# A change to a kernel

A Trainium2 kernel in raw Bass. Each change is traced through the code before it is run; then its result is given, and at the end why.

## The inputs

From the reference program:

~~~python
D_MODEL = 1024
BATCH = 1
SEQ = 256
DEPTH = 1
MEM_LEN = 256
HEAD_DIM = 128
ATTN_HEADS = 6
ATTN_KV_HEADS = 2
ATTN_GROUP = ATTN_HEADS // ATTN_KV_HEADS
WINDOW = 128
BLOCK = 128
ROPE_DIM = HEAD_DIM // 4
ROPE_THETA = 500000.0
LRU_WIDTH = 768
LRU_BLOCKS = 6
LRU_BLOCK_W = LRU_WIDTH // LRU_BLOCKS
CONV_WIDTH = 4
CONV_LEFT = CONV_WIDTH // 2
LRU_C = 8.0
MEM_HEADS = 4
N_BRANCH = 3
PEER_HEADS = 8
PEER_KEYS = 128
PEER_EXPERTS = PEER_KEYS * PEER_KEYS
PEER_QDIM = 256
PEER_HALF = PEER_QDIM // 2
PEER_TOPK = 16
PEER_CHUNK = 128
EPS = 1e-6
NEG_INF = -1e30
ATTN_Q_W = ATTN_HEADS * HEAD_DIM
ATTN_KV_W = ATTN_KV_HEADS * HEAD_DIM
MEM_Q_W = MEM_HEADS * HEAD_DIM
GATE_W = N_BRANCH * D_MODEL
IN_W = ATTN_Q_W + 2 * ATTN_KV_W + 2 * LRU_WIDTH + MEM_Q_W + GATE_W
DEPTH_2 = 2
MIX_WIDTH = 512
N_BRANCH_2 = 4
RET_HEADS = 4
RET_DK = MIX_WIDTH // RET_HEADS
RET_DV = MIX_WIDTH // RET_HEADS
RET_CHUNK = 128
ROPE_BASE = 10000.0
CONV_CH = MIX_WIDTH
CONV_WIDTH_2 = 31
SWA_HEADS = 8
def setup_inputs(seed=0):
    out = dict(first_inputs(seed))
    for name, value in second_inputs(seed + 1).items():
        if name != "x":
            out[name + "_2"] = value
    return out
def setup_inputs(seed=0):
    import zlib
    import numpy as np
    out = dict(_drawn_inputs(seed))
    spreads = {}
    factors = {'attn_sink': 8.0, 'lru_br': 2.734, 'swa_sinks_2': 2.986, 'g_mem': 2.724, 'lru_bi': 2.96}
    for name, (base, spread) in spreads.items():
        noise = np.random.default_rng([zlib.crc32(name.encode()), seed]).standard_normal(out[name].shape)
        drawn = base * np.exp(spread * noise) if base else spread * noise
        out[name] = __import__('jax').numpy.asarray(drawn.astype(out[name].dtype))
    for name, factor in factors.items():
        out[name] = (out[name] * factor).astype(out[name].dtype)
    return out
~~~

## The kernel

This version passes the check below. Parts that the changes do not touch are left out, as marked.

~~~python
import numpy as np
import concourse.bass as bass
from concourse import mybir
ALU = mybir.AluOpType
ACT = mybir.ActivationFunctionType
AXIS_X = mybir.AxisListType.X
F32 = mybir.dt.float32
F32R = mybir.dt.float32r
U32 = mybir.dt.uint32
I32 = mybir.dt.int32
P = 128
TOKENS, D = 256, 1024
TILES = TOKENS // P
KD = D // P
# ... lines 15 to 21 left out
ROPE_DIM, ROPE_THETA = 32, 500000.0
WINDOW = 128
PEER_HEADS, KEYS, TOPK = 8, 128, 16
# ... lines 25 to 34 left out
BRANCH_ORDER = (0, 1, 3, 2)
# ... lines 36 to 74 left out
def shape_constants():
# ... lines 76 to 80 left out
    half = ROPE_DIM // 2
# ... lines 82 to 117 left out
LAYER_CONSTS = ("ret_cos", "ret_sin", "swap2", "decay", "tril", "half_ones")
BIAS_CONSTS = ("bucket", "outside")
def pack(c, names):
    return np.concatenate([c[n] for n in names], axis=1)
# ... lines 122 to 131 stand in the diff
    def __init__(self, hi, lo):
        self.hi, self.lo = hi, lo
    def at(self, f):
        return Pair(f(self.hi), f(self.lo))
class Rounds:
    def __init__(self, k):
        self.k, self.unit, self.stages = k, 0, set()
    def reached(self, key, i):
        return self.unit > self.k.place_of[key, i]
    def run(self, main, sides):
        sides = list(sides)
        for _ in main:
            for s in list(sides):
                if next(s, "end") == "end":
                    sides.remove(s)
        for s in sides:
            for _ in s:
                pass
# ... lines 150 to 152 left out
def pipeline(generators, distance=2):
    waiting, live, rounds = list(generators), [], 0
    while waiting or live:
        if waiting and rounds % distance == 0:
# ... lines 157 to 164 left out
        self.e, self.sem, self.count = engine, k.sem(name), 0
    def then(self, instruction):
        self.count += 1
        instruction.then_inc(self.sem, 1)
        self.e.wait_ge(self.sem, self.count)
class Kernel:
    def __init__(self, nc, dram, out):
        self.nc, self.dram, self.out = nc, dram, out
        self.sems, self.names, self.address = {}, 0, {}
        self.top = (nc.sbuf_base + 63) // 64 * 64
        self.end = nc.sbuf_usable_end
        self.bank = [nc.alloc_psum_tensor(f"stream_bank{i}", [P, 512], F32) for i in range(STREAM_BANKS)]
        self.bank += [nc.alloc_psum_tensor(f"side_bank{i}", [P, 512], F32) for i in range(5)]
        self.free = [self.sem(f"bank_free{i}") for i in range(8)]
        self.uses, self.over, self.bank_of = [0] * 8, {}, {}
# ... lines 180 to 182 left out
        self.tiles()
    def sem(self, name):
        if name not in self.sems:
            self.sems[name] = self.nc.alloc_semaphore(name)
# ... lines 187 to 199 stand in the diff
    def width(self, n):
        return self.plan[n][1].shape[-1]
    def place(self, name, shape, dtype=F32, at=None):
        size = 4 * int(np.prod(shape[1:]))
        size = (size + 31) // 32 * 32
        if at is None:
            at = self.top
            self.top += size
        assert at + size <= self.end, (name, at + size - self.end)
        self.names += 1
        t = self.nc.alloc_sbuf_tensor_at(f"{name}_{self.names}", list(shape), dtype, offset=at)
        self.address[t.name] = at
        return t
    def addr(self, t):
        return self.address[t.name]
    def pair(self, name, shape, at=None):
# ... lines 216 to 232 left out
        self.cols = self.place("cols", [P, COLS_N])
        self.base = base = self.place("base_consts", [P, 2 * P + 1])
        self.ident, self.iota, self.inv_freq = base[:, 0:P], base[:, P:2 * P], base[:, 2 * P:2 * P + 1]
# ... lines 236 to 238 left out
        self.X = self.place("X", [P, TILES, D])
# ... lines 240 to 247 left out
    def mixer_tiles(self, phase):
        self.top = phase
# ... lines 250 to 261 left out
        self.gates = self.place("gates", [P, 24, TOKENS])
        at = self.addr(self.gates)
# ... lines 264 to 272 left out
        self.S = [self.place(f"S{i}", [P, 512]) for i in range(2)]
# ... lines 274 to 277 left out
        self.ang, self.kk = (self.place(n, [P, TOKENS], at=self.addr(self.lru_i) + 1024 * i)
                             for i, n in enumerate(("ang", "kk")))
        self.rope_tmp = self.place("rope_tmp", [P, TOKENS])
        self.x_res = self.place("x_res", [P, TILES, D], at=self.addr(self.qk))
    def peer_tiles(self, phase):
# ... lines 283 to 318 stand in the diff
        widths = {"ret_cos": TOKENS, "ret_sin": TOKENS, "swap2": P, "decay": RET_HEADS * TOKENS, "tril": P, "half_ones": P}
        at, c = 0, {}
        for n in LAYER_CONSTS:
            c[n] = self.lc[:, at:at + widths[n]]
# ... lines 323 to 326 left out
        self.bias = self.place("bias", [P, SWA_HEADS, 2 * P])
# ... lines 328 to 355 left out
        at = self.addr(self.gates2)
# ... lines 357 to 361 left out
STATS = {n: i + 1 for i, n in enumerate(("nm", "nx", "nf", "nl", "n1.0", "n2.0", "n1.1", "n2.1"))}
# ... lines 363 to 366 left out
class Head:
    def __init__(self, k, kind, h, layer=0):
        self.kind, self.h = kind, h
        if kind == "swa":
            self.place = place = h
            c, half = divmod(h, 2)
# ... lines 373 to 414 left out
def pe_program(k):
    nc, pe = k.nc, k.nc.tensor
    mm, U, at = nc.tensor.matmul, k.place_of, Rounds(k)
    unit_mm, tm_mm = k.sem("unit_mm"), k.sem("tm_mm")
    rotation, turn, tm_count = [0, 1, 2], [0], [0]
    k.mm_done = {}
    def take(b, label):
        if k.uses[b]:
            pe.wait_ge(k.free[b], k.uses[b])
        k.uses[b] += 1
        k.over[label] = (k.free[b], k.uses[b])
        k.bank_of[label] = b
        return k.bank[b]
    def mm3(out, l, r, start, stop):
        mm(out, l.hi, r.hi, start=start, stop=False)
        mm(out, l.hi, r.lo, start=False, stop=False)
        return mm(out, l.lo, r.hi, start=False, stop=stop)
# ... lines 432 to 435 left out
    def fm_unit(key, i, rhs, chunks, outs=1, ready=None):
        n = U[key, i]
        w = unit(n)
        bank = take(rotation[turn[0] % len(rotation)], (key, i))
        turn[0] += 1
        for j in range(outs):
            for c in range(chunks):
                if ready is not None:
                    pe.wait_ge(*ready(c))
                a = (j * chunks + c) * P
                last = mm3(bank[:, j * TOKENS:(j + 1) * TOKENS], w.at(lambda t: t[:, a:a + P]),
                           rhs.at(lambda t: t[:, c, :]), c == 0, c == chunks - 1)
        last.then_inc(unit_mm, 1)
        at.unit = n + 1
    def tm_unit(key, i, lhs, first, chunks, width, banks, start, stop, ready=None):
# ... lines 451 to 469 left out
        at.unit = n + 1
    def keep_warm(name):
        bank = take(SIDE + 4, ("warm", name))
        for _ in range(KEEP_WARM):
# ... lines 474 to 495 left out
        bank = take(SIDE + s.place % 2, ("score", s.number))
        for sem, count in ready:
            pe.wait_ge(sem, count)
        for (t, k0, kn), (a, _) in zip(s.segments, s.where):
# ... lines 500 to 505 left out
        bank = take(SIDE + 2, ("turn", s.number))
        pe.wait_ge(k.sem("normed"), s.number + 1)
        for (t, k0, kn), (a, _) in zip(s.segments, s.where):
# ... lines 509 to 513 left out
        bank = take(SIDE + 3, ("head", s.number))
# ... lines 515 to 524 left out
        for half in range(2):
# ... lines 526 to 528 left out
    def mixer():
# ... lines 530 to 532 left out
        for _ in norm_turns(k.m_in, "nm"):
# ... lines 534 to 573 left out
        def rope():
            for c in ROPE_ORDER:
# ... lines 576 to 581 left out
                mm(bank[:, 0:TOKENS], k.swap1, k.qk[:, c, :], start=True, stop=True).then_inc(k.sem("rope_mm"), 1)
# ... lines 583 to 594 left out
        def main():
# ... lines 596 to 611 left out
            for key, n, first, chunks in SPANS:
# ... lines 613 to 618 left out
                part = k.branch.at(lambda t: t[:, first:first + chunks, :])
# ... lines 620 to 625 left out
    def peer():
        keep_warm("nf")
        for _ in norm_turns(k.X, "nf"):
# ... lines 629 to 673 stand in the diff
            pe.wait_ge(k.sem("expert_lo"), j + 1)
            one = ep.at(lambda x: x[:, :].unsqueeze(1))
            tm_unit("peer_v", j, one, 0, 1, 1024, banks, j == 0, j == KEYS - 1)
        keep_warm("nl")
    def layer(l):
        name = lambda s: f"{s}.{l}"
        keep_warm(name("n1"))
        for _ in norm_turns(k.X, name("n1")):
# ... lines 682 to 762 left out
        def retention_head(h):
# ... lines 764 to 770 left out
            scores = k.S2[h % 2]
# ... lines 772 to 867 left out
        for _ in norm_turns(k.X, name("n2")):
# ... lines 869 to 882 left out
def act_program(k):
    nc, act = k.nc, k.nc.scalar
    activation, U, at = nc.scalar.activation, k.place_of, Rounds(k)
    unit_mm, own = k.sem("unit_mm"), Own(k, act, "act_own")
# ... lines 887 to 894 left out
    def advance(key, i):
        n = U[key, i]
        hi(n + AHEAD)
        at.unit = n + 1
        return n
    def evict(key, i, dst, func=ACT.Copy, **kw):
        n = advance(key, i)
        b = k.bank_of[key, i]
        act.wait_ge(unit_mm, n + 1)
        activation(dst, k.bank[b][:, 0:TOKENS], func, **kw).then_inc(k.free[b], 1)
# ... lines 905 to 912 left out
        for (t, h), (sem, count) in ready:
# ... lines 914 to 916 left out
        last.then_inc(k.sem("norm_squares"), 1)
        act.wait_ge(k.sem("norm_sums"), STATS[name])
        activation(r, r, ACT.Sqrt, scale=1.0 / D).then_inc(k.sem("norm_roots"), 1)
# ... lines 920 to 928 left out
    def split_hi(dst, src, sem, scale=1.0):
        activation(dst, src, ACT.Copy, scale=scale).then_inc(k.sem(sem), 1)
# ... lines 931 to 935 left out
        src, scale = (k.bank[b], s.scale) if s.bias is None else (s.S, 1.0)
# ... lines 937 to 960 left out
    def mixer():
# ... lines 962 to 968 left out
        for _ in memory:
# ... lines 970 to 991 left out
        def lru_gates(i):
            j, bank = i % LRU_BATCH, k.bank[SIDE + 4]
            for kind in range(2):
# ... lines 995 to 1001 left out
                for d in range(2):
                    last = activation(dst[:, j, d, :], bank[:, d * TOKENS:(d + 1) * TOKENS], ACT.Tanh, scale=0.5,
                                      bias=hb[:, kind * 12 + d * 6 + i:kind * 12 + d * 6 + i + 1])
# ... lines 1005 to 1040 left out
        def attention():
            while not at.reached("qm", MEM_HEADS - 1) or "rope_tables" not in at.stages:
                yield
            act.wait_ge(unit_mm, U["vm", 3] + 1)
# ... lines 1045 to 1093 left out
    def peer():
        act.wait_ge(*k.over["w_out", 1, 1])
        norm_stats("nf", k.X, [((t, h), k.over["w_out", h, t]) for h in range(2) for t in range(TILES)], k.squares2)
        for _ in norm_hi("nf", "g_ffn", k.h2T):
# ... lines 1098 to 1147 stand in the diff
                expert_hi(j + 2)
            advance("peer_v", j)
        norm_stats("nl", k.X, [((t, h), k.over["peer_v", t, h]) for t in range(TILES) for h in range(2)], k.squares2)
    def layer(l):
        name = lambda s: f"{s}.{l}"
        pieces = [(t, h) for t in range(TILES) for h in range(2)]
        if l == 0:
            ready = [(th, (k.sem("x_final"), i + 1)) for i, th in enumerate(pieces)]
# ... lines 1156 to 1158 left out
        for _ in norm_hi(name("n1"), name("norm1"), k.hT2):
# ... lines 1160 to 1165 left out
        def convolution():
# ... lines 1167 to 1185 left out
            for i in range(KM):
                act.wait_ge(k.sem("conv_normed"), KM * l + i + 1)
                own.then(activation(k.cv[:, i, :], k.cv[:, i, :], ACT.Silu, scale=k.col(name("cln_g"), i),
                                    bias=k.col(name("cln_b"), i)))
# ... lines 1190 to 1327 left out
        for _ in norm_hi(name("n2"), name("norm2"), k.hT2):
# ... lines 1329 to 1345 left out
def dve_program(k):
    nc, dve, V = k.nc, k.nc.vector, k.nc.vector
    U, at, own = k.place_of, Rounds(k), Own(k, dve, "dve_own")
    unit_mm, unit_hi, unit_lo = k.sem("unit_mm"), k.sem("unit_hi"), k.sem("unit_lo_dve")
# ... lines 1350 to 1357 left out
    def advance(key, i):
        n = U[key, i]
        lo(n + AHEAD)
        at.unit = n + 1
        return n
    def norm_sums(name):
        sq, r = k.small(name + "_sq", 2 * TILES), k.small(name + "_r", TILES)
        dve.wait_ge(k.sem("norm_squares"), STATS[name])
# ... lines 1366 to 1390 left out
        bank, label, n = k.bank[SIDE + s.place % 2], ("score", s.number), len(s.where)
# ... lines 1392 to 1423 left out
        for half in range(2):
# ... lines 1425 to 1448 left out
    def mixer():
# ... lines 1450 to 1456 left out
        for _ in memory:
# ... lines 1458 to 1538 left out
        def lru():
            yield from tables()
            for i in range(LRU_BLOCKS):
# ... lines 1542 to 1546 left out
                sums = k.bank[SIDE + 4][:, i % 2 * TOKENS:(i % 2 + 1) * TOKENS]
# ... lines 1548 to 1565 left out
            def add(i):
                c = ROPE_ORDER[i]
                dve.wait_ge(k.sem("rope_mul"), i + 1)
                V.tensor_tensor(k.qk[:, c, :], k.qk[:, c, :], turned(i), ALU.add).then_inc(k.free[SIDE + 2 + i % 2], 1)
# ... lines 1570 to 1590 left out
        def main():
# ... lines 1592 to 1606 left out
            for place, (key, n, first, chunks) in enumerate(SPANS):
                while key not in at.stages:
                    yield
                if place == 0:
                    dve.wait_ge(*k.over["gate", 23])
                outs = 2 if chunks == 4 else 1
                for i in range(KD // outs):
                    advance(key, i)
                    gate = k.gates[:, n * KD + i * outs:n * KD + (i + 1) * outs, :]
# ... lines 1616 to 1619 left out
                    else:
                        dve.wait_ge(unit_mm, U[key, i] + 1)
                        own.then(V.scalar_tensor_tensor(product, gate[:, 0, :], 1.0, product, ALU.add, ALU.mult))
                        V.tensor_tensor(total, total, product, ALU.add).then_inc(k.free[b], 1)
# ... lines 1624 to 1630 left out
    def top16(src, values, places):
        own.then(V.max(values[:, 0:8], src))
        own.then(V.max_index(places[:, 0:8], values[:, 0:8], src))
        own.then(V.match_replace(src, values[:, 0:8], src, -3.0e38))
        own.then(V.max(values[:, 8:16], src))
        own.then(V.max_index(places[:, 8:16], values[:, 8:16], src))
    def peer():
        norm_diag("nf")
        for _ in norm_lo("nf", "g_ffn", k.h2T):
# ... lines 1640 to 1727 stand in the diff
        for t in range(TILES):
            for h in range(2):
                cols = slice(h * 512, (h + 1) * 512)
                V.scalar_tensor_tensor(k.X[:, t, cols], k.X[:, t, cols], r[:, t:t + 1], k.g_final[:, cols], ALU.mult,
                                       ALU.mult).then_inc(k.sem("x_final"), 1)
    def layer(l):
        name = lambda s: f"{s}.{l}"
        norm_diag(name("n1"))
        for _ in norm_lo(name("n1"), name("norm1"), k.hT2):
# ... lines 1737 to 1757 left out
        def convolution():
            bank, mean, var = k.bank[SIDE + 4], k.t2[:, 0, :], k.t2[:, 1, :]
            for i in range(KM):
# ... lines 1761 to 1763 left out
                sums = bank[:, i % 2 * TOKENS:(i % 2 + 1) * TOKENS]
# ... lines 1765 to 1770 left out
                V.scalar_tensor_tensor(k.cv[:, i, :], k.cu[:, i, j:j + TOKENS], w(j), sums, ALU.mult, ALU.add).then_inc(
# ... lines 1772 to 1784 left out
            V.tensor_scalar(var, bank[:, TOKENS:2 * TOKENS], 1.0 / MIX, EPS, ALU.mult, ALU.add).then_inc(k.free[SIDE + 4], 1)
# ... lines 1786 to 1791 left out
            for i in range(KM):
# ... lines 1793 to 1795 left out
                V.tensor_tensor(k.ys.lo[:, 4 + i, :], u, k.ys.hi[:, 4 + i, :], ALU.subtract).then_inc(k.sem("conv_lo"), 1)
# ... lines 1797 to 1828 left out
            def add(c):
                dve.wait_ge(k.sem("rot_mul"), 8 * l + c + 1)
                V.tensor_tensor(k.rqk[:, c, :], k.rqk[:, c, :], turned(c), ALU.add).then_inc(k.free[SIDE + 2 + (c + 1) % 2], 1)
# ... lines 1832 to 1918 left out
        def main():
# ... lines 1920 to 1940 left out
            for place, n in enumerate(BRANCH_ORDER):
# ... lines 1942 to 1945 left out
                for i in range(KD // 2):
# ... lines 1947 to 1951 left out
                    first = BRANCH_ORDER[0] * KD + 2 * i
# ... lines 1953 to 1978 left out
        for _ in norm_lo(name("n2"), name("norm2"), k.hT2):
            pass
        for i in range(KF):
# ... lines 1982 to 1988 left out
            dve.wait_ge(unit_mm, n + 1)
            V.tensor_tensor(u, u, k.bank[k.bank_of[up]][:, 0:TOKENS], ALU.mult).then_inc(k.free[k.bank_of[up]], 1)
# ... lines 1991 to 1998 left out
def pool_program(k):
    nc, pool, G = k.nc, k.nc.gpsimd, k.nc.gpsimd
    U, at, own = k.place_of, Rounds(k), Own(k, pool, "pool_own")
    def lo(n):
# ... lines 2003 to 2006 left out
        G.tensor_tensor(k.unit_lo[s][:, 0:w], k.raw[n % RAW_SLOTS][:, 0:w], k.unit_hi[s][:, 0:w],
                        ALU.subtract).then_inc(k.sem("unit_lo_pool"), 1)
    def advance(key, i):
        n = U[key, i]
        lo(n + AHEAD)
        at.unit = n + 1
# ... lines 2013 to 2017 left out
    def mixer():
# ... lines 2019 to 2024 left out
        def rope():
# ... lines 2026 to 2029 left out
            for i, c in enumerate(ROPE_ORDER):
# ... lines 2031 to 2035 left out
                G.tensor_tensor(k.qk[:, c, :], k.qk[:, c, :], k.rope_c[:, :], ALU.mult).then_inc(k.sem("rope_mul"), 1)
                yield
        def tables():
# ... lines 2039 to 2053 left out
            G.tensor_scalar(c8, c8, -LRU_C / 2, None, ALU.mult).then_inc(k.sem("rates"), 1)
        at.run(units(("km", 4), ("vm", 4), ("va", 2), *MIXER_FM, ("gate", 24), ("p_mem", KD // 2), ("p_attn", KD),
                     ("p_lru", KD)), [tables(), rope()])
        for _ in units(("w_out", 8)):
            pass
# ... lines 2059 to 2074 stand in the diff
        name = lambda s: f"{s}.{l}"
        if l == 0:
            pool.wait_ge(k.sem("landed_layer_consts"), 16)
        pool.wait_ge(k.sem("landed_ws"), 16 * (l + 1))
        for i in range(4):
            cols = slice(i * P, (i + 1) * P)
            last = G.tensor_tensor(k.ws[:, cols], k.ws[:, cols], k.tril, ALU.mult)
        last.then_inc(k.sem("ws_masked"), 1)
        def gating_norm():
            while not at.reached(name("gv"), 3):
                yield
            for t in range(TILES):
# ... lines 2087 to 2092 left out
                G.tensor_tensor(v, v, k.lnb[:, MIX:], ALU.add).then_inc(k.sem("gvn"), 1)
# ... lines 2094 to 2098 left out
        def retention():
            for c in range(8):
# ... lines 2101 to 2103 left out
                G.tensor_tensor(k.rqk[:, c, :], k.rqk[:, c, :], k.ret_cos, ALU.mult).then_inc(k.sem("rot_mul"), 1)
# ... lines 2105 to 2111 left out
        for _ in units((name("w_out"), 8)):
# ... lines 2113 to 2116 left out
        for _ in units((name("ffn_out"), KF)):
# ... lines 2118 to 2122 left out
def sp_program(k):
    nc, sp, a, U = k.nc, k.nc.sync, k.dram, k.place_of
    dma = nc.sync.dma_start
    def load(n):
        if n >= RAW_SLOTS:
            sp.wait_ge(*k.lo_ready[n - RAW_SLOTS])
        dma(k.raw[n % RAW_SLOTS][:, 0:k.width(n)], k.plan[n][1]).then_inc(k.sem(f"landed_raw{n % RAW_SLOTS}"), 16)
    loaded = [0]
    def load_until(n):
        while loaded[0] < n:
            load(loaded[0])
            loaded[0] += 1
    def fetch(dst, src, landed):
        dma(dst, src).then_inc(k.sem(landed), 16)
# ... lines 2137 to 2149 left out
    load_until(U["p_attn", 0] + 6)
    sp.wait_ge(k.sem("pv"), HEADS_MIXER)
    fetch(k.x_res[:, :, :], a["x"], "landed_x_res")
    load_until(U["peer_q", 0] + 6)
# ... lines 2154 to 2161 stand in the diff
    fetch(k.lc[:, :], a["layer_consts"], "landed_layer_consts")
    layer_weights(0)
    fetch(k.bias_consts[:, :], a["bias_consts"], "landed_bias_consts")
    fetch(k.rel_bias[0:BUCKETS, :], a["rel_bias"], "landed_bias_consts")
    load_until(U["cg.0", 0] + 19)
    scratch = nc.dram_tensor("bias_scratch", [SWA_HEADS * P * SKEW], F32, kind="Internal").ap()
    sp.wait_ge(*k.over["bias", SWA_HEADS - 2])
    sp.wait_ge(*k.over["bias", SWA_HEADS - 1])
    fetch(scratch.rearrange("(h p m) -> p h m", h=SWA_HEADS, p=P), k.bias_rows[:, :, :], "landed_bias_rows")
    for h in range(SWA_HEADS):
        load_until(U["cg.0", 0] + 19 + h)
        if h == 0:
            sp.wait_ge(k.sem("landed_bias_rows"), 16)
# ... lines 2175 to 2177 left out
    for l in range(1, LAYERS):
        load_until(U[f"cg.{l}", 0] + 6)
        for t in range(TILES):
            for h in range(2):
                sp.wait_ge(*k.over[f"ffn_out.{l - 1}", t, h])
        layer_weights(l)
    load_until(len(k.plan))
    last = f"ffn_out.{LAYERS - 1}"
    for t in range(TILES):
        for h in range(2):
            cols = slice(h * 512, (h + 1) * 512)
            sp.wait_ge(*k.over[last, t, h])
            dma(k.out[:, t, cols], k.X[:, t, cols]).then_inc(k.sem("written"), 16)
    sp.wait_ge(k.sem("written"), 16 * 2 * TILES)
# ... lines 2192 to 2196 left out
    def add(key, array):
        src = a[array]
        for i in range(src.shape[0]):
            plan.append(((key, i), src[i]))
# ... lines 2201 to 2309 left out
~~~

## The check

Each version is built for the chip and then run in the instruction-level simulator with its race detector on. The run must end, and the outputs must be finite and agree with the reference within bounds. A version can fail by a data race, a semaphore race, a deadlock, NaN or inf, wrong values, a read of memory that it has not written, or a refusal by the build. The simulator fills memory that was never written with NaN and refuses most reads of bytes that still belong to an earlier tile. The race detector takes semaphore waits and drains, with what follows from them, as order. Queue order serves between TensorE's matmuls and transposes, except in the row-tile case below; on another engine it does not order a compute instruction's write after an earlier compute instruction's read, whatever the distance. It also counts as data races, when nothing orders them, two engines on one PSUM bank and 32-partition quadrant, reads included; two matmuls from different row tiles of one tiling mode into one bank and quadrant; and two Pool instructions in which different Q7 cores both read or both write the same 16 partitions, the cores being counted from each operand's start partition. A wait on an engine's compute instruction covers its earlier compute instructions. Most reads of SBUF or PSUM bytes last written under another tensor's name are refused, padding included.

## Change 1, to the kernel above

~~~diff
--- before.py
+++ after.py
@@ -122,10 +122,21 @@
 STREAM_BANKS, SIDE = 3, 3
 RAW_SLOTS, SPLIT_SLOTS = 3, 4
 AHEAD = SPLIT_SLOTS - 1
-HOTS, GROUP = 3, 4
+SETS, GROUP = 3, 4
+GROUPS = TOKENS // GROUP
+GATES_FROM, GATES_OVER = 55, 70
+SLOTS_EXP, SLOTS_TURN = (21, 46), (28, 54)
 HEADS_MIXER = MEM_HEADS + Q_HEADS
 TOKEN_MAJOR = ("vm", "va", "w_out", "peer_v", "rv", "gv", "sv", "ffn_out")
-LATE = 70 * 1024
+TOPK_AT = 72 * 1024
+def built_in(g):
+    return GATES_FROM + g * GATES_OVER // GROUPS
+def groups_built(r):
+    return [g for g in range(GROUPS) if built_in(g) == r]
+def tokens_gated(r):
+    return GROUP * sum(built_in(g) + 2 <= r for g in range(GROUPS))
+def units_gated(r):
+    return sum(tokens_gated(j) > 0 for j in range(r + 1))
 def wide(ap, n):
     return ap.unsqueeze(2).to_broadcast([ap.shape[0], ap.shape[1], n])
 class Pair:
@@ -187,13 +198,15 @@
         return self.sems[name]
     def lo_count(self):
         U = self.place_of
-        alone = [(U["peer_u", LATE // 1024] + AHEAD, U["cg.0", 0] + AHEAD)]
+        alone = [(U["peer_v", 0] + AHEAD, U["cg.0", 0] + AHEAD)]
         alone += [(U[f"gt.{l}", 0] - 8 + AHEAD, U[f"ffn_out.{l}", KF - 1] + 1 + AHEAD) for l in range(LAYERS)]
         self.lo_engine, self.lo_ready = [], []
         counts = {"dve": 0, "pool": 0}
         for n in range(len(self.plan)):
             turns = 2 if U["p_attn", 0] + AHEAD <= n < U["peer_q", 0] + AHEAD else 8
             by = "dve" if n % turns == 0 or any(a <= n < b for a, b in alone) else "pool"
+            if U["peer_u", 0] + AHEAD <= n < U["peer_v", 0] + AHEAD:
+                by = "pool"
             counts[by] += 1
             self.lo_engine.append(by)
             self.lo_ready.append((self.sem(f"unit_lo_{by}"), counts[by]))
@@ -283,36 +296,39 @@
         self.top = phase
         self.experts = self.place("experts", [P, KEYS, TOKENS])
         self.h2T = self.pair("h2T", [P, KD, TOKENS])
-        self.slot_T = self.place("slot_T", [P, 3, TOKENS])
+        self.slot_T = self.place("slot_T", [P, 4, TOKENS])
+        x, tail = self.addr(self.X), self.top
+        first, second = (x, x + 3072, tail), (x + 1024, x + 4096, x + 6144)
+        self.distance = [self.place(f"distance{i}", [P, 2, P], at=first[i]) for i in range(SETS)]
+        self.first_hot = [self.place(f"first_hot{i}", [P, 2, P], F32R, at=first[i]) for i in range(SETS)]
+        self.second_hot = [self.place(f"second_hot{i}", [P, 2, 2, P], F32R, at=second[i]) for i in range(SETS)]
         hot = self.addr(self.h2T.hi)
-        self.first_hot = [self.place(f"first_hot{i}", [P, GROUP, P], at=hot + 2048 * i) for i in range(HOTS)]
-        self.second_hot = [self.place(f"second_hot{i}", [P, GROUP, P], at=hot + 2048 * (HOTS + i)) for i in range(HOTS)]
-        self.minus_key = self.place("minus_key", [P, TOKENS], at=hot + 4096 * HOTS)
         self.epair = [self.pair(f"expert_pair{i}", [P, TOKENS], at=hot + i * 2048) for i in range(3)]
         self.g_final = self.place("g_final", [P, D], at=hot + 8192)
         ex = self.addr(self.experts)
         self.squares2 = self.place("squares2", [P, TILES, D], at=ex)
-        at = [ex + LATE]
-        def in_late(name, shape, dtype=F32):
+        at = [ex + TOPK_AT]
+        def in_experts(name, shape, dtype=F32):
             t = self.place(name, shape, dtype, at=at[0])
             at[0] += 4 * int(np.prod(shape[1:]))
             assert at[0] <= ex + 128 * 1024
             return t
         HP = 2 * PEER_HEADS
-        self.queries = in_late("queries", [P, HP, TOKENS])
-        self.sub_keys = in_late("sub_keys", [P, HP, KEYS])
-        self.scores = in_late("key_scores", [P, HP, KEYS])
-        self.top_v = in_late("top_v", [P, HP, TOPK])
-        self.top_i = in_late("top_i", [P, HP, TOPK], U32)
-        self.top_f = in_late("top_f", [P, HP, TOPK])
-        self.pairs = in_late("pair_sums", [P, PEER_HEADS, TOPK, TOPK])
-        self.hot = in_late("hot", [P, PEER_HEADS, TOPK, TOPK])
-        self.best_v = in_late("best_v", [P, PEER_HEADS, TOPK])
-        self.best_p = in_late("best_p", [P, PEER_HEADS, TOPK], U32)
-        self.part_u = in_late("part_u", [P, PEER_HEADS, TOPK], U32)
-        self.part_f = in_late("part_f", [P, PEER_HEADS, TOPK])
-        self.picked = in_late("picked", [P, 3, PEER_HEADS, TOPK])
-        self.gate_sums = in_late("gate_sums", [P, PEER_HEADS])
+        self.queries = in_experts("queries", [P, HP, TOKENS])
+        self.sub_keys = in_experts("sub_keys", [P, HP, KEYS])
+        self.scores = [in_experts(f"key_scores{t}", [P, HP, KEYS]) for t in range(TILES)]
+        self.top_v = in_experts("top_v", [P, HP, TOPK])
+        self.top_i = in_experts("top_i", [P, HP, TOPK], U32)
+        self.top_f = in_experts("top_f", [P, HP, TOPK])
+        self.pairs = in_experts("pair_sums", [P, PEER_HEADS, TOPK, TOPK])
+        self.hot = self.place("hot", [P, PEER_HEADS, TOPK, TOPK], at=self.addr(self.pairs))
+        self.best_v = in_experts("best_v", [P, PEER_HEADS, TOPK])
+        self.best_p = in_experts("best_p", [P, PEER_HEADS, TOPK], U32)
+        self.part_u = in_experts("part_u", [P, PEER_HEADS, TOPK], U32)
+        self.part_f = in_experts("part_f", [P, PEER_HEADS, TOPK])
+        self.picked = in_experts("picked", [P, 3, PEER_HEADS, TOPK])
+        self.gate_sums = in_experts("gate_sums", [P, PEER_HEADS])
+        self.gate_hi = in_experts("gate_hi", [P, TOKENS], F32R)
     def layer_tiles(self, phase):
         self.top = phase
         self.lc = self.place("layer_consts", [P, self.dram["layer_consts"].shape[-1]])
@@ -629,45 +645,44 @@
             pass
         for i in range(2 * PEER_HEADS):
             fm_unit("peer_q", i, k.h2T, KD, ready=chunks_of("nf") if i == 0 else None)
-        def topk():
-            for t in range(TILES):
-                for b4 in range(4):
-                    bank = take(SIDE + b4, ("scores", t, b4))
-                    if t == 0 and b4 == 0:
-                        pe.wait_ge(*k.over["peer_q", 2 * PEER_HEADS - 1])
-                        pe.wait_ge(k.sem("landed_sub_keys"), 16)
-                    for j in range(4):
-                        i = 4 * b4 + j
-                        last = mm(bank[:, j * P:(j + 1) * P], k.queries[:, i, t * P:(t + 1) * P], k.sub_keys[:, i, :],
-                                  start=True, stop=True)
-                    last.then_inc(k.sem("scores_mm"), 1)
-                yield
-                for _ in range(2 * PEER_HEADS + PEER_HEADS + 6 + 4):
-                    yield
-                bank = take(SIDE + 4, ("slots", t))
-                pe.wait_ge(k.sem("slots_picked"), t + 1)
-                for j in range(3):
-                    last = nc.tensor.transpose(bank[:, j * P:(j + 1) * P],
-                                               k.picked[:, j, :, :].rearrange("p a b -> p (a b)"), k.ident)
-                last.then_inc(k.sem("slots_turned"), 1)
-                yield
-            at.stages.add("topk")
-        def activations():
-            for j in range(KEYS):
-                while j == LATE // 1024 and "topk" not in at.stages:
-                    yield
-                fm_unit("peer_u", j, k.h2T, KD)
-                yield
-        at.run(activations(), [topk()])
-        for n in range(TOKENS // GROUP):
-            fh, sh = k.first_hot[n % HOTS], k.second_hot[n % HOTS]
-            bank = take(SIDE + n % 4, ("hot", n))
-            pe.wait_ge(k.sem("hot_dve"), n + 1)
-            pe.wait_ge(k.sem("hot_pool"), n + 1)
-            pe.wait_ge(k.sem("hot_act"), n + 1)
-            for j in range(GROUP):
-                last = mm(bank[:, j * P:(j + 1) * P], fh[:, j, :], sh[:, j, :], start=True, stop=True)
-            last.then_inc(k.sem("hot_mm"), 1)
+        def scores(t):
+            for b4 in range(4):
+                bank = take(SIDE + b4, ("scores", t, b4))
+                for j in range(4):
+                    i = 4 * b4 + j
+                    last = mm(bank[:, j * P:(j + 1) * P], k.queries[:, i, t * P:(t + 1) * P], k.sub_keys[:, i, :],
+                              start=True, stop=True)
+                last.then_inc(k.sem("scores_mm"), 1)
+        def turn_slots(t):
+            bank = take(SIDE + 4, ("slots", t))
+            pe.wait_ge(k.sem("slots_picked"), t + 1)
+            for j in range(3):
+                last = nc.tensor.transpose(bank[:, j * P:(j + 1) * P],
+                                           k.picked[:, j, :, :].rearrange("p a b -> p (a b)"), k.ident)
+            last.then_inc(k.sem("slots_turned"), 1)
+        def spread_gates(g):
+            bank = take(SIDE + g % 2, ("gates", g))
+            for half in range(2):
+                n = 2 * g + half
+                first, second = k.first_hot[n % SETS], k.second_hot[n % SETS]
+                pe.wait_ge(k.sem("first_hot"), n + 1)
+                pe.wait_ge(k.sem("second_hot"), n + 1)
+                for j in range(2):
+                    out = bank[:, (2 * half + j) * P:(2 * half + j + 1) * P]
+                    mm(out, first[:, j, :], second[:, j, 0, :], start=True, stop=False)
+                    last = mm(out, first[:, j, :], second[:, j, 1, :], start=False, stop=True)
+                last.then_inc(k.sem("gates_mm"), 1)
+        pe.wait_ge(*k.over["peer_q", 2 * PEER_HEADS - 1])
+        pe.wait_ge(k.sem("landed_sub_keys"), 16)
+        scores(0)
+        for r in range(KEYS):
+            fm_unit("peer_u", r, k.h2T, KD)
+            if r == 1:
+                scores(1)
+            if r in SLOTS_TURN:
+                turn_slots(SLOTS_TURN.index(r))
+            for g in groups_built(r - 1):
+                spread_gates(g)
         banks = [[take(SIDE + 2 * t + h, ("peer_v", t, h)) for h in range(2)] for t in range(TILES)]
         for j in range(KEYS):
             ep = k.epair[j % 3]
@@ -1098,50 +1113,71 @@
             pass
         for i in range(2 * PEER_HEADS):
             evict("peer_q", i, k.queries[:, i, :])
-        def topk():
-            for t in range(TILES):
-                for b4 in range(4):
-                    act.wait_ge(k.sem("scores_mm"), 4 * t + b4 + 1)
-                    activation(k.scores[:, 4 * b4:4 * b4 + 4, :],
-                               k.bank[SIDE + b4][:, :].rearrange("p (a k) -> p a k", a=4), ACT.Copy).then_inc(k.free[SIDE + b4], 1)
-                yield
-                for _ in range(2 * PEER_HEADS + PEER_HEADS + 6 + 1):
-                    yield
-                gate = k.picked[:, 2, :, :]
-                act.wait_ge(k.sem("gate_diff"), t + 1)
-                activation(gate, gate, ACT.Exp).then_inc(k.sem("gate_exp"), 1)
-                yield
-                yield
-                yield
-                act.wait_ge(k.sem("slots_turned"), t + 1)
-                activation(k.slot_T[:, :, t * P:(t + 1) * P],
-                           k.bank[SIDE + 4][:, 0:3 * P].rearrange("p (a k) -> p a k", a=3), ACT.Copy).then_inc(k.free[SIDE + 4], 1)
-                yield
-            at.stages.add("topk")
-        def activations():
-            for j in range(KEYS):
-                while j == LATE // 1024 and "topk" not in at.stages:
-                    yield
-                evict("peer_u", j, k.experts[:, j, :], ACT.Gelu_apprx_tanh)
-                yield
-        at.run(activations(), [topk()])
-        act.wait_ge(*k.over["slots", 1])
-        own.then(activation(k.minus_key[:, :], k.slot_T[:, 1, :], ACT.Copy, scale=-1.0))
-        for n in range(TOKENS // GROUP):
-            sh = k.second_hot[n % HOTS]
-            if n >= HOTS:
-                act.wait_ge(k.sem("hot_mm"), n - HOTS + 1)
-            for j in range(GROUP - 1):
-                t = n * GROUP + j
-                last = activation(sh[:, j, :], k.iota, ACT.Abs, bias=k.minus_key[:, t:t + 1])
+        def score_rows(t):
+            for b4 in range(4):
+                act.wait_ge(k.sem("scores_mm"), 4 * t + b4 + 1)
+                activation(k.scores[t][:, 4 * b4:4 * b4 + 4, :],
+                           k.bank[SIDE + b4][:, :].rearrange("p (a k) -> p a k", a=4), ACT.Copy).then_inc(k.free[SIDE + b4], 1)
+        def gate_exp(t):
+            gate = k.picked[:, 2, :, :]
+            act.wait_ge(k.sem("gate_diff"), t + 1)
+            activation(gate, gate, ACT.Exp).then_inc(k.sem("gate_exp"), 1)
+        def slot_columns(t):
+            cols = slice(t * P, (t + 1) * P)
+            act.wait_ge(k.sem("slots_turned"), t + 1)
+            own.then(activation(k.slot_T[:, 0:3, cols], k.bank[SIDE + 4][:, 0:3 * P].rearrange("p (a k) -> p a k", a=3),
+                                ACT.Copy))
+            activation(k.gate_hi[:, cols], k.slot_T[:, 2, cols], ACT.Copy).then_inc(k.free[SIDE + 4], 1)
+        def first_keys(g, half):
+            n, tokens = 2 * g + half, 2 - half
+            if n == 0:
+                act.wait_ge(k.sem("landed_x_out"), 16 * 2 * TILES)
+            if n >= SETS:
+                act.wait_ge(k.sem("gates_mm"), n - SETS + 1)
+            away, hot = k.distance[n % SETS], k.first_hot[n % SETS]
+            for j in range(tokens):
+                t = g * GROUP + 2 * half + j
+                last = activation(away[:, j, :], k.iota, ACT.Abs, scale=-1.0, bias=k.slot_T[:, 0, t:t + 1])
             own.then(last)
-            activation(sh[:, 0:GROUP - 1, :], sh[:, 0:GROUP - 1, :], ACT.Relu, scale=-1.0, bias=1.0).then_inc(k.sem("hot_act"), 1)
+            activation(hot[:, 0:tokens, :], away[:, 0:tokens, :], ACT.Relu, scale=-1.0, bias=1.0).then_inc(
+                k.sem("first_hot"), 1)
+        def evict_gated(r):
+            b, m = k.bank_of["peer_u", r], tokens_gated(r)
+            act.wait_ge(unit_mm, U["peer_u", r] + 1)
+            if m:
+                if units_gated(r) > 2:
+                    act.wait_ge(k.sem("unit_gated"), units_gated(r) - 2)
+                last = activation(k.bank[SIDE + 2 + r % 2][:, 0:m], k.bank[b][:, 0:m],
+                                  ACT.Gelu_apprx_tanh)
+            if m < TOKENS:
+                last = activation(k.experts[:, r, m:], k.bank[b][:, m:TOKENS], ACT.Gelu_apprx_tanh)
+            last.then_inc(k.free[b], 1)
         def expert_hi(j):
+            if j == 0:
+                act.wait_ge(unit_mm, U["peer_u", KEYS - 1] + 1)
+                act.wait_ge(*k.over["gates", GROUPS - 1])
+            if j == 1:
+                act.wait_ge(k.sem("unit_gated"), units_gated(KEYS - 1))
             if j >= 3:
                 act.wait_ge(unit_mm, U["peer_v", j - 3] + 1)
             split_hi(k.epair[j % 3].hi[:, :], k.experts[:, j, :], "expert_hi")
-        act.wait_ge(*k.over["hot", TOKENS // GROUP - 1])
-        expert_hi(0)
+        score_rows(0)
+        for r in range(KEYS):
+            advance("peer_u", r)
+            groups = groups_built(r)
+            for g in groups:
+                first_keys(g, 0)
+            if r == KEYS - 1:
+                expert_hi(0)
+            evict_gated(r)
+            for g in groups:
+                first_keys(g, 1)
+            if r == 1:
+                score_rows(1)
+            if r in SLOTS_EXP:
+                gate_exp(SLOTS_EXP.index(r))
+            if r in SLOTS_TURN:
+                slot_columns(SLOTS_TURN.index(r))
         expert_hi(1)
         for j in range(KEYS):
             if j + 2 < KEYS:
@@ -1640,88 +1676,102 @@
             pass
         for i in range(2 * PEER_HEADS):
             advance("peer_q", i)
-        def topk():
+        def topk(t):
             pair_shape, hot_shape, best_shape = list(k.pairs.shape), list(k.hot.shape), list(k.best_v.shape)
-            for t in range(TILES):
-                yield
-                for i in range(2 * PEER_HEADS):
-                    if i % 4 == 0:
-                        dve.wait_ge(*k.over["scores", t, i // 4])
-                    top16(k.scores[:, i, :], k.top_v[:, i, :], k.top_i[:, i, :])
-                    yield
-                own.then(V.tensor_copy(k.top_f[:, :, :], k.top_i[:, :, :]))
-                v4 = k.top_v[:, :, :].rearrange("p (h two) k -> p h two k", two=2)
-                own.then(V.tensor_tensor(k.pairs[:, :, :, :], v4[:, :, 0, :].unsqueeze(3).to_broadcast(pair_shape),
-                                         v4[:, :, 1, :].unsqueeze(2).to_broadcast(pair_shape), ALU.add))
-                for h in range(PEER_HEADS):
-                    top16(k.pairs[:, h, :, :].rearrange("p a b -> p (a b)"), k.best_v[:, h, :], k.best_p[:, h, :])
-                    yield
-                f4 = k.top_f[:, :, :].rearrange("p (h two) k -> p h two k", two=2)
-                part_u, part_f, best_p, hot = k.part_u[:, :, :], k.part_f[:, :, :], k.best_p[:, :, :], k.hot[:, :, :, :]
-                for part in range(2):
-                    if part == 0:
-                        own.then(V.tensor_single_scalar(part_u, best_p, 4, ALU.logical_shift_right))
-                    else:
-                        own.then(V.tensor_single_scalar(part_u, best_p, 15, ALU.bitwise_and))
-                    own.then(V.tensor_copy(part_f, part_u))
-                    own.then(V.tensor_tensor(hot, part_f.unsqueeze(3).to_broadcast(hot_shape),
-                                             k.iota[:, 0:TOPK].unsqueeze(1).unsqueeze(1).to_broadcast(hot_shape),
-                                             ALU.is_equal))
-                    yield
-                    own.then(V.tensor_tensor(hot, hot, f4[:, :, part, :].unsqueeze(2).to_broadcast(hot_shape), ALU.mult))
-                    yield
-                    own.then(V.tensor_reduce(k.picked[:, part, :, :], hot, AXIS_X, ALU.add))
-                    yield
-                gate, sums = k.picked[:, 2, :, :], k.gate_sums[:, :]
-                V.tensor_tensor(gate, k.best_v[:, :, :], k.best_v[:, :, 0:1].to_broadcast(best_shape),
-                                ALU.subtract).then_inc(k.sem("gate_diff"), 1)
-                yield
-                yield
-                dve.wait_ge(k.sem("gate_exp"), t + 1)
-                own.then(V.tensor_reduce(sums, gate, AXIS_X, ALU.add))
-                own.then(V.reciprocal(sums, sums))
-                V.tensor_tensor(gate, gate, sums.unsqueeze(2).to_broadcast(best_shape), ALU.mult).then_inc(
-                    k.sem("slots_picked"), 1)
-                yield
-                yield
-                dve.wait_ge(*k.over["slots", t])
-                yield
-            at.stages.add("topk")
-        def activations():
-            for j in range(KEYS):
-                while j == LATE // 1024 and "topk" not in at.stages:
-                    yield
-                advance("peer_u", j)
-                yield
-        at.run(activations(), [topk()])
-        def apply_gates(n):
-            view = k.experts[:, :, n * GROUP:(n + 1) * GROUP]
-            dve.wait_ge(k.sem("hot_mm"), n + 1)
-            V.tensor_tensor(view, view, k.bank[SIDE + n % 4][:, :].rearrange("p (t j) -> p j t", t=GROUP),
-                            ALU.mult).then_inc(k.free[SIDE + n % 4], 1)
-        dve.wait_ge(*k.over["peer_u", KEYS - 1])
-        for n in range(TOKENS // GROUP):
-            fh = k.first_hot[n % HOTS]
-            if n >= HOTS:
-                dve.wait_ge(k.sem("hot_mm"), n - HOTS + 1)
-            for j in range(GROUP - 1):
-                t = n * GROUP + j
-                last = V.tensor_scalar(fh[:, j, :], k.iota, k.slot_T[:, 0, t:t + 1], k.slot_T[:, 2, t:t + 1],
-                                       ALU.is_equal, ALU.mult)
-            last.then_inc(k.sem("hot_dve"), 1)
-            if n:
-                apply_gates(n - 1)
-        apply_gates(TOKENS // GROUP - 1)
+            for i in range(2 * PEER_HEADS):
+                if i % 4 == 0:
+                    dve.wait_ge(*k.over["scores", t, i // 4])
+                top16(k.scores[t][:, i, :], k.top_v[:, i, :], k.top_i[:, i, :])
+            own.then(V.tensor_copy(k.top_f[:, :, :], k.top_i[:, :, :]))
+            v4 = k.top_v[:, :, :].rearrange("p (h two) k -> p h two k", two=2)
+            own.then(V.tensor_tensor(k.pairs[:, :, :, :], v4[:, :, 0, :].unsqueeze(3).to_broadcast(pair_shape),
+                                     v4[:, :, 1, :].unsqueeze(2).to_broadcast(pair_shape), ALU.add))
+            for h in range(PEER_HEADS):
+                top16(k.pairs[:, h, :, :].rearrange("p a b -> p (a b)"), k.best_v[:, h, :], k.best_p[:, h, :])
+            if t:
+                dve.wait_ge(*k.over["slots", t - 1])
+            gate, sums = k.picked[:, 2, :, :], k.gate_sums[:, :]
+            V.tensor_tensor(gate, k.best_v[:, :, :], k.best_v[:, :, 0:1].to_broadcast(best_shape),
+                            ALU.subtract).then_inc(k.sem("gate_diff"), 1)
+            f4 = k.top_f[:, :, :].rearrange("p (h two) k -> p h two k", two=2)
+            part_u, part_f, best_p, hot = k.part_u[:, :, :], k.part_f[:, :, :], k.best_p[:, :, :], k.hot[:, :, :, :]
+            for part in range(2):
+                if part == 0:
+                    own.then(V.tensor_single_scalar(part_u, best_p, 4, ALU.logical_shift_right))
+                else:
+                    own.then(V.tensor_single_scalar(part_u, best_p, 15, ALU.bitwise_and))
+                own.then(V.tensor_copy(part_f, part_u))
+                own.then(V.tensor_tensor(hot, part_f.unsqueeze(3).to_broadcast(hot_shape),
+                                         k.iota[:, 0:TOPK].unsqueeze(1).unsqueeze(1).to_broadcast(hot_shape),
+                                         ALU.is_equal))
+                own.then(V.tensor_tensor(hot, hot, f4[:, :, part, :].unsqueeze(2).to_broadcast(hot_shape), ALU.mult))
+                own.then(V.tensor_reduce(k.picked[:, part, :, :], hot, AXIS_X, ALU.add))
+            dve.wait_ge(k.sem("gate_exp"), t + 1)
+            own.then(V.tensor_reduce(sums, gate, AXIS_X, ALU.add))
+            own.then(V.reciprocal(sums, sums))
+            V.tensor_tensor(gate, gate, sums.unsqueeze(2).to_broadcast(best_shape), ALU.mult).then_inc(
+                k.sem("slots_picked"), 1)
+        iota = k.bank[SIDE + 4][:, 3 * P:4 * P]
+        def second_keys(g, half):
+            n = 2 * g + half
+            if n == 0:
+                dve.wait_ge(k.sem("landed_x_out"), 16 * 2 * TILES)
+            if n >= SETS:
+                dve.wait_ge(k.sem("gates_mm"), n - SETS + 1)
+            if half:
+                t = g * GROUP + GROUP - 1
+                V.tensor_scalar(k.first_hot[n % SETS][:, 1, :], iota, k.slot_T[:, 0, t:t + 1], None, ALU.is_equal)
+            for j in range(2):
+                t = g * GROUP + 2 * half + j
+                last = V.scalar_tensor_tensor(k.second_hot[n % SETS][:, j, :, :],
+                                              iota.unsqueeze(1).to_broadcast([P, 2, P]), k.slot_T[:, 1, t:t + 1],
+                                              k.slot_T[:, 2:4, t:t + 1].to_broadcast([P, 2, P]), ALU.is_equal, ALU.mult)
+            last.then_inc(k.sem("second_hot"), 1)
+        def apply_gates(g, r):
+            tokens = slice(g * GROUP, (g + 1) * GROUP)
+            gates = k.bank[SIDE + g % 2][:, :].rearrange("p (t j) -> p j t", t=GROUP)
+            dve.wait_ge(k.sem("gates_mm"), 2 * g + 2)
+            V.tensor_copy(k.experts[:, r:, tokens], gates[:, r:, :])
+            dve.wait_ge(*k.over["peer_u", r - 1])
+            V.tensor_tensor(k.experts[:, 0:r, tokens], k.experts[:, 0:r, tokens], gates[:, 0:r, :], ALU.mult).then_inc(
+                k.free[SIDE + g % 2], 1)
+        def gate_unit(r):
+            m = tokens_gated(r)
+            if m == 0:
+                return
+            row = k.experts[:, r, 0:m]
+            dve.wait_ge(*k.over["peer_u", r])
+            dve.wait_ge(*k.over["gates", m // GROUP - 1])
+            V.tensor_tensor(row, row, k.bank[SIDE + 2 + r % 2][:, 0:m], ALU.mult).then_inc(
+                k.sem("unit_gated"), 1)
         def expert_lo(j):
             dve.wait_ge(k.sem("expert_hi"), j + 1)
             ep = k.epair[j % 3]
             V.tensor_tensor(ep.lo[:, :], k.experts[:, j, :], ep.hi[:, :], ALU.subtract).then_inc(k.sem("expert_lo"), 1)
+        V.tensor_copy(iota, k.iota)
+        for t in range(TILES):
+            topk(t)
+        for t in range(TILES):
+            cols = slice(t * P, (t + 1) * P)
+            dve.wait_ge(*k.over["slots", t])
+            own.then(V.tensor_tensor(k.slot_T[:, 3, cols], k.slot_T[:, 2, cols], k.gate_hi[:, cols], ALU.subtract))
+        for r in range(KEYS):
+            advance("peer_u", r)
+            if r:
+                gate_unit(r - 1)
+            for g in groups_built(r - 2):
+                apply_gates(g, r)
+            for g in groups_built(r):
+                second_keys(g, 0)
+                second_keys(g, 1)
         expert_lo(0)
+        gate_unit(KEYS - 1)
         expert_lo(1)
         for j in range(KEYS):
             if j + 2 < KEYS:
                 expert_lo(j + 2)
             advance("peer_v", j)
+        dve.wait_ge(k.sem("landed_x_back"), 16 * 2 * TILES)
         add_wide("peer_v", KEYS - 1)
         r = norm_sums("nl")
         dve.wait_ge(k.sem("landed_g_final"), 16)
@@ -2059,16 +2109,6 @@
     def peer():
         for _ in units(("peer_q", 2 * PEER_HEADS), ("peer_u", KEYS)):
             pass
-        pool.wait_ge(*k.over["slots", TILES - 1])
-        pool.wait_ge(k.sem("unit_mm"), U["peer_u", KEYS - 1] + 1)
-        for n in range(TOKENS // GROUP):
-            fh, sh, t = k.first_hot[n % HOTS], k.second_hot[n % HOTS], n * GROUP + GROUP - 1
-            if n >= HOTS:
-                pool.wait_ge(k.sem("hot_mm"), n - HOTS + 1)
-            G.tensor_scalar(fh[:, GROUP - 1, :], k.iota, k.slot_T[:, 0, t:t + 1], k.slot_T[:, 2, t:t + 1], ALU.is_equal,
-                            ALU.mult)
-            G.tensor_scalar(sh[:, GROUP - 1, :], k.iota, k.slot_T[:, 1, t:t + 1], None, ALU.is_equal).then_inc(
-                k.sem("hot_pool"), 1)
         for _ in units(("peer_v", KEYS)):
             pass
     def layer(l):
@@ -2154,8 +2194,20 @@
     sp.wait_ge(k.sem("norm_turned"), TURNS["nf"] + KD // 2)
     sp.wait_ge(k.sem("norm_hi"), TURNS["nf"] + KD // 2)
     fetch(k.sub_keys[:, :, :], a["sub_keys"].rearrange("p (a k) -> p a k", a=2 * PEER_HEADS), "landed_sub_keys")
-    load_until(U["peer_v", 0] + 6)
-    sp.wait_ge(*k.over["hot", TOKENS // GROUP - 1])
+    x_scratch = nc.dram_tensor("x_scratch", [P, TILES, D], F32, kind="Internal").ap()
+    pieces = [(t, slice(h * 512, (h + 1) * 512)) for t in range(TILES) for h in range(2)]
+    sp.wait_ge(k.sem("norm_squares"), STATS["nf"])
+    for i, (t, cols) in enumerate(pieces):
+        load_until(U["peer_u", 0] + 8 + i)
+        fetch(x_scratch[:, t, cols], k.X[:, t, cols], "landed_x_out")
+    load_until(U["peer_v", 0] + 4)
+    sp.wait_ge(k.sem("gates_mm"), 2 * GROUPS)
+    sp.wait_ge(k.sem("landed_x_out"), 16 * 2 * TILES)
+    for i, (t, cols) in enumerate(pieces):
+        load_until(U["peer_v", 0] + 4 + i)
+        fetch(k.X[:, t, cols], x_scratch[:, t, cols], "landed_x_back")
+    load_until(U["peer_v", 0] + 10)
+    sp.wait_ge(k.sem("unit_mm"), U["peer_u", KEYS - 1] + 1)
     fetch(k.g_final[:, :], a["g_final"], "landed_g_final")
     load_until(U["cg.0", 0] + 6)
     sp.wait_ge(k.sem("x_final"), 4)
~~~

### Trace

1. Hunks in order.
- Constants: SETS=3, GROUP=4, GROUPS=64, GATES_FROM=55, GATES_OVER=70, `built_in`, `tokens_gated`, `units_gated`.
- `lo_count`: peer_u lo splits all go to pool; the DVE-alone range starts at peer_v.
- `peer_tiles`: slot_T gets 4 rows; distance/first_hot/second_hot sit over X and the tail; scores per t; `hot` aliases pairs; gate_hi is new.
- PE: scores, turn_slots and spread_gates go inside the peer_u loop.
- ACT: first_keys, evict_gated, expert_hi.
- DVE: topk, second_keys, apply_gates, gate_unit.
- Pool: hot work removed.
- SP: X goes out to x_scratch and back.

2. Schedule numbers. built_in(g)=55+g*70//64: g=0→55, 1→56, 10→65, 63→55+68=123. The step is 1 or 2, so most r hold one group and none holds two. tokens_gated(r)=4·count(built_in+2≤r): r=57→4, r=125→256, r=127→256. units_gated(57)=1, units_gated(127)=71.

3. Space. X is 2·1024·4=8192 bytes. first: x (distance and first_hot 1024 bytes, x..x+1024), x+3072..4096, and tail..tail+1024. second: x+1024..3072, x+4096..6144, x+6144..8192. All are disjoint. The tail uses `at=`, so top does not move; the assert checks the end. experts 128 KiB + h2T 16 KiB + slot_T 4 KiB + 1 KiB tail = 149 KiB, above a phase that cannot be formed from the printed lines. The top-k area from 72 KiB: queries 16K, sub_keys 8K, scores 16K, top_v/i/f 3K, pairs 8K, best_v/p and part_u/f 2K, picked 1.5K, gate_sums 32 bytes, gate_hi 1K: 55.53 KiB, and 72+55.53=127.53, under 128. It fits.

4. Does experts row r overwrite top-k data still in use? Row 72 starts the queries; rows 72–87 queries, 88–95 sub_keys, 96–111 scores, from 112 top_v. ACT writes row 72 at r=72 in evict_gated, after slot_columns(1) at r=54, which waited on slots_turned 2. That follows slots_picked 2, the end of topk(1). The scores matmuls finished before. Closed for ACT. DVE's apply_gates at g=0 (r=57) writes `experts[:, r:, tokens]`, rows 57..127, into the top-k area: DVE did topk earlier, with `own.then`. gate_hi lies in that area too, read by the DVE subtract under own.then before. best_v's read by gate_diff was waited through gate_exp, an ACT wait on it. The final gate multiply reads sums; slots_picked is awaited through slots. Closed.

5. "A read of bytes last written under another name": in experts rows 57..127, columns 0:m of row r are written by the copies; the remaining columns by evict_gated with `m:`. For r=57, m=4: ACT writes columns 4:256 and DVE's copy wrote columns 0:4. For group g applied in iteration r=built_in+2, tokens_gated(r) includes it: unit r has m covering it. Rows 0:r of those tokens are multiplied; rows r.. hold gates, later multiplied in gate_unit. Consistent. With r=125 for g=63, rows 125..127 are gates only.

6. Does ACT evict of row r columns m.. race with DVE's apply_gates? apply copies row r columns of group g, which are below m. The ACT write at earlier rows finishes by `over["peer_u", r-1]`, waited before the multiply. The copy touches rows ≥r in columns ACT no longer writes. DVE reads the gelu from bank SIDE+2+r%2, columns 0:m, written by ACT.

7. Bank check: SIDE+2/3 hold gelu; spread_gates use SIDE+g%2; SIDE+4 holds slots (columns 0:384) and iota (384:512). At r=1, scores(1) takes SIDE+0..3; score_rows(1) frees them. Gelu starts at r=57, after. Gelu in SIDE+2+r%2 against earlier PE scores: ACT itself waited scores_mm 8. ACT's own reads of that bank precede its write by many instructions; topk's `over["scores"]` release was waited by DVE, and ACT's later wait on slots_turned 2 covers it transitively through DVE and PE. Closed.

8. Gelu ring: unit r writes a bank after `unit_gated >= units_gated(r)-2`. For r=59, units_gated=3, wait 1: unit 57 gated, same parity. DVE reads unit r after `over["peer_u", r]`, ACT's release. ACT writing bank 2+r%2 while DVE reads the other is a different bank. peer_v takes SIDE+2 and SIDE+3 (t=1): `take` waits only on free counts, last from scores(1). Does PE wait for DVE's gate reads? PE waits `expert_lo` j+1 first at j=0; expert_lo(0) precedes gate_unit(127) on DVE. The take occurs earlier, but the first peer_v matmul needs expert_lo 1, printed before `tm_unit("peer_v", j, one...`. gate_unit(127) reads bank SIDE+3 after expert_lo(0). So can peer_v j=0 write SIDE+3 = t=0,h=0→SIDE+0; h=1→SIDE+1; t=1→SIDE+2, SIDE+3 while DVE reads SIDE+3? the printed loop shows only the wait `expert_lo, j+1`, with j=0 satisfied by expert_lo(0).

9. Could something else order it? The lines before the wait in that loop are left in part: the diff's context ends at `ep = k.epair[j % 3]`, and the next printed line is `pe.wait_ge(k.sem("expert_lo"), j + 1)`, contiguous with it. tm_unit is left out and passes no ready. SIDE+3's writers need gate_unit(127) complete: DVE order is expert_lo(0), gate_unit(127), expert_lo(1). expert_lo(0) needs expert_hi 1, issued by ACT before evict_gated(127). PE waits unit_lo of peer_v 0, which comes from lo(n+AHEAD): peer_v 0's split was advanced at peer_u 125, and so is earlier. Nothing printed closes this: a data race on SIDE+3, columns 0:256, partitions 0–127.

10. The ACT side of that bank: at r=127, `expert_hi(0)` is issued before `evict_gated(127)`, which then writes `bank[SIDE+3][:, 0:256]` (m=256). So the chain expert_hi 1 → expert_lo 1 → PE passes with ACT's gelu write to SIDE+3 still unordered too. That write's signal goes to `k.free[b]` with b the rotation bank, so `take(SIDE+3)` does not see it. unit_gated is waited by ACT and not by the printed PE lines. For SIDE+2, unit 126's gate_unit precedes expert_lo(0) on DVE, so a wait on expert_lo covers it. Only unit 127 is open.

11. Remaining places. SETS ring: n≥3 waits gates_mm n-2, so set reuse is safe; distance is read by the Relu before first_hot's signal. The last half of first_hot is split: ACT writes index 0, DVE index 1, and PE waits for both. X back-copy: gates_mm 128 and landed_x_out 64 are waited, and DVE waits landed_x_back 64 before add_wide. epair overlaying h2T: expert_hi(0) waits unit_mm of peer_u 127. g_final waits the same count. The second_keys operands: in0 is PSUM and in1 SBUF, one PSUM tensor; gate_unit and apply_gates likewise.

12. Deadlock? spread_gates(g) runs after peer_u unit built+1, and apply_gates at r=built+2 waits peer_u r-1, which ACT releases without waiting on this group. ACT at r=127 waits over gates 63 (applied at DVE r=125) and does not need unit 127's evict. second_keys(63, 1), n=127, waits gates_mm 125, group 62's first half, which PE issues without waiting on group 63. No cycle.

13. Forecast. The order is missing on every schedule: peer_v's first accumulation into SIDE+3 is held only by expert_lo(0), which precedes both ACT's unit-127 gelu write and DVE's read of it. Only the unprinted body of `tm_unit` could add a wait, and the call gives it no `ready`. A data race is the expected first failure.

Verdict before the run: it fails with a data race (chance of passing: 15 in 100).

### Result

The version failed with a data race.

~~~text
PsumBankConflict: PSUM bank conflict (core 0): PE WRITE(side_bank3) and the earlier Activation WRITE(side_bank3) both use PSUM bank 6, partitions 0-31, and nothing orders them: the earlier instruction is Activation instruction #1022 and engine PE is only synchronized with Activation instructions through #1021.
Prior Instruction I-19228 : ACT Activation wait:S[unit_gated]>=69 out=[dt.float32@side_bank3_set:[[512, 128], [1, 256]]] in=[dt.float32@stream_bank2_set:[[512, 128], [1, 256]], 0, 1, 0] func=ActivationFunctionType.Gelu_apprx_tanh  update:S[bank_free2]++1
Current Instruction I-7163 :  PE Matmult out=[dt.float32@side_bank3_set:[[512, 128], [1, 512]]] in=[dt.float32r@unit_hi2_12_60_set+512:[[1024, 128], [1, 512]], dt.float32r@expert_pair0_hi_65_113_set+128:[[256, 128], [1, 128]]] start_tensor_calc=True stop_tensor_calc=False tile_size=(128, 128) tile_position=(0, 0) 
~~~

## Trying a fix

Steps 8 to 10 found this: I-19228, `wait:S[unit_gated]>=69`, is unit 127's gelu write to side_bank3 in `evict_gated`; I-7163 is the `peer_v` write there, reading `expert_pair0`. PE must wait for all 71 `unit_gated` counts, covering both the ACT write and the DVE read.

~~~diff
--- before.py
+++ after.py
@@ -684,4 +684,5 @@
             for g in groups_built(r - 1):
                 spread_gates(g)
+        pe.wait_ge(k.sem("unit_gated"), units_gated(KEYS - 1))
         banks = [[take(SIDE + 2 * t + h, ("peer_v", t, h)) for h in range(2)] for t in range(TILES)]
         for j in range(KEYS):
~~~

Count 71 arrives with `gate_unit(127)`, which first waits `over["peer_u", 127]`, so the wait covers both the gelu write and its read. SIDE+2 is covered as well, and SIDE+0 and SIDE+1 have counted releases. Nothing before that count needs a `peer_v` matmul, so no cycle appears. The remaining risk is a fault after this point that the first stop hid, in the return of X or the values; it looks small. Chance of passing: 86 in 100.

The patched version passed the check.

The run confirms that a PE wait for `unit_gated` 71 closes the order on SIDE+3, and that nothing behind it fails in the simulator; the patched version was not run on a chip. It cures the fault. "PE must wait for all 71" is too strong: issuing `expert_lo(0)` after `gate_unit(KEYS - 1)` would also give the order. Given up is the overlap of the first `peer_v` matmuls into SIDE+0 to SIDE+2 with unit 127's gating.

## Why change 1 failed

The deciding rule, stated in the check and on the Trainium skill's PSUM page: two engines on one bank and quadrant need an order. In the kernel before the change, SIDE banks held only matmul results here, and `apply_gates` freed them through `k.free[SIDE + n % 4]`, which `take` counts. A chip would be exposed too: the PSUM page gives `PSUM_COLLISION` and dropped or wrong data for such overlaps, though overlap on a chip is not run.

The trace in hindsight. Step 10 decided it: it names the ACT Gelu write into SIDE+3 that the message reports. Step 9 reached the same gap through DVE's read, an overlap the message does not name; the one repair wait covers both. Step 11 has one slip: "in0 is PSUM and in1 SBUF, one PSUM tensor; gate_unit and apply_gates likewise". In `gate_unit` in0 is `row` in SBUF and in1 the bank, and the multiply in `apply_gates` is the same way round; one PSUM input each still holds. Step 13 says that `expert_lo(0)` precedes ACT's Gelu write; it precedes only DVE's read, and nothing orders it against the Gelu, which merely follows `expert_hi(0)` on ACT. Step 1 drops `AHEAD`: both `lo_count` ranges start three units later than it says. It also puts all of `scores` inside the peer_u loop, while `scores(0)` is issued before it. None of these slips changes the verdict. Step 9 rested on the unprinted `tm_unit`; the message settles that it supplies no wait that covers the Gelu write. The pass of the patched version, which differs by one wait, agrees with steps 3 to 7 and 12 finding no further fault in the simulator.

To carry over. When a PSUM bank gains a use outside its take-and-free count, check that the next owner is ordered, by its own wait or through other waits, after every write and read that another engine makes in that use. Here the open accesses were those of the last trip, issued after the signals that let the owner start.
